# A change to a kernel

A Trainium2 kernel in raw Bass. Each change is traced through the code before it is run; then its result is given, and at the end why.

## The inputs

From the reference program:

~~~python
D_MODEL = 1024
BATCH = 1
SEQ = 256
DEPTH = 2
CONV_DIM = 512
CONV_WIDTH = 3
RET_HEADS = 4
RET_HEAD_DIM = 128
RET_DIM = RET_HEADS * RET_HEAD_DIM
GLA_HEADS = 4
GLA_KEY_HEAD_DIM = 64
GLA_VAL_HEAD_DIM = 128
GLA_KEY_DIM = GLA_HEADS * GLA_KEY_HEAD_DIM
GLA_VAL_DIM = GLA_HEADS * GLA_VAL_HEAD_DIM
GLA_GATE_RANK = 16
GLA_GATE_TAU = 16.0
N_BRANCHES = 3
CHUNK = 64
D_FF = (((8 * D_MODEL + 2) // 3 + 255) // 256) * 256
ROPE_BASE = 10000.0
EPS = 1e-6
IN_COLS = 3 * CONV_DIM + 4 * RET_DIM + 2 * GLA_KEY_DIM + 2 * GLA_VAL_DIM + GLA_GATE_RANK + N_BRANCHES * D_MODEL
GRID_W = 64
CTX_LEN = 256
CONV_K = 31
MLSTM_HEADS = 4
MLSTM_DIM = 1024
MLSTM_HEAD_DIM = MLSTM_DIM // MLSTM_HEADS
MLSTM_CHUNK = 64
M_INIT = -1e30
ATTN_HEADS = 8
ATTN_KV_HEADS = 2
ATTN_GROUP = ATTN_HEADS // ATTN_KV_HEADS
ATTN_HEAD_DIM = 64
ATTN_DIM = ATTN_HEADS * ATTN_HEAD_DIM
KV_DIM = ATTN_KV_HEADS * ATTN_HEAD_DIM
Q_BLOCK = 128
ROPE_THETA = 10000.0
D_FF_2 = 2816
FFN_CONV_K = 3
N_BRANCH = 3
def setup_inputs(seed=0):
    out = dict(first_inputs(seed))
    for name, value in second_inputs(seed + 1).items():
        if name != "x":
            out[name + "_2"] = value
    return out
def setup_inputs(seed=0):
    import zlib
    import numpy as np
    out = dict(_drawn_inputs(seed))
    spreads = {}
    factors = {'ada_b_2': 4.141,
     'norm1_w_2': 8.0,
     'norm2_w_2': 8.0,
     'branch_gate_b_2': 8.0,
     'conv_dw_b_2': 8.0,
     'conv_ln_w_2': 8.0,
     'conv_ln_b_2': 8.0,
     'mlstm_norm_w_2': 8.0,
     'q_norm_w_2': 8.0,
     'k_norm_w_2': 8.0,
     'ffn_conv_b_2': 8.0}
    for name, (base, spread) in spreads.items():
        noise = np.random.default_rng([zlib.crc32(name.encode()), seed]).standard_normal(out[name].shape)
        drawn = base * np.exp(spread * noise) if base else spread * noise
        out[name] = jnp.asarray(drawn.astype(out[name].dtype))
    for name, factor in factors.items():
        out[name] = (out[name] * factor).astype(out[name].dtype)
    return out
~~~

## The kernel

This version passes the check below. Parts that the changes do not touch are left out, as marked.

~~~python
import numpy as np
import concourse.bass as bass
from concourse import mybir
from concourse.alu_op_type import AluOpType as ALU
F32 = mybir.dt.float32
F32R = mybir.dt.float32r
I32 = mybir.dt.int32
ACT = mybir.ActivationFunctionType
AX_X = mybir.AxisListType.X
P = 128
D = 1024
KD = D // P
SEQ = 256
T2 = 2 * SEQ
X_PIECES = 4
CTX, LAT = (0, SEQ), (SEQ, T2)
DEPTH = 2
EPS = 1e-6
CONV = 512
RH, RD = 4, 128
# ... lines 21 to 25 left out
FF_HALF = NFF // 2
# ... lines 27 to 35 left out
UNIT = 8
RAW, SPLIT = 3, 4
# ... lines 38 to 41 left out
ADA_SLOTS = 6
# ... lines 43 to 150 left out
        for half in range(2):
# ... lines 152 to 227 left out
TILES = stream_tiles()
# ... lines 229 to 303 left out
        elif name in ("q_norm_w_2", "k_norm_w_2"):
# ... lines 305 to 315 left out
def constants():
# ... lines 317 to 342 left out
    half = RD // 2
    at("inv_freq")[:, 0] = np.tile((10000.0 ** (-np.arange(half, dtype=np.float32) / half)).astype(np.float32), 2)
    decay = np.zeros((P, RH, 3, P), np.float32)
    for h in range(RH):
        log_g = np.log(1.0 - 2.0 ** (-5.0 - h))
        for b, off in enumerate((0, P, 0)):
# ... lines 349 to 351 left out
    for i, m in enumerate(GLA_LEVELS):
# ... lines 353 to 355 left out
class Expect:
    def __init__(self, engine):
        self.engine, self.seen = engine, {}
    def need(self, sem, more=1):
        self.seen[sem.name] = self.seen.get(sem.name, 0) + more
        self.engine.wait_ge(sem, self.seen[sem.name])
    def later(self, sem, more):
        self.seen[sem.name] = self.seen.get(sem.name, 0) + more
        return self.seen[sem.name]
class Chain:
    def __init__(self, engine, sem):
        self.engine, self.sem, self.n = engine, sem, 0
    def do(self, instruction):
        instruction.then_inc(self.sem, 1)
        self.n += 1
        return self.n
    def settle(self, n=None):
# ... lines 373 to 379 stand in the diff
class Place:
    def __init__(self):
        self.first_out, self.first_block, self.outs = [], [], []
        self.bank, self.before, last_out = [], [], {}
        out = block = 0
        for t in TILES:
            self.first_out.append(out)
            self.first_block.append(block)
# ... lines 388 to 390 left out
            self.outs.append(n)
# ... lines 392 to 400 left out
            for i in range(out, out + n):
                at = pool[(pool.index(self.bank[-1]) + 1) % len(pool)] if i and self.bank[-1] in pool else pool[0]
# ... lines 403 to 420 left out
PLACE = Place()
FFN2_AT = [next(i for i, t in enumerate(TILES) if t.name == "fa" and t.layer == l) for l in range(DEPTH)]
def load_order():
# ... lines 424 to 430 left out
    for l in range(DEPTH):
# ... lines 432 to 441 left out
        for i in range(ADA_LAYER):
            first = at(4) if i % ADA_SLOTS == ADA_SLOTS - 1 else at(0)
# ... lines 444 to 446 left out
def mixer_stack_kernel(nc, stream, vectors, consts, decay, gla_masks, positions, x_in, ctx_in, out):
    names = set()
    class Region:
# ... lines 450 to 462 left out
        def part(self, size):
# ... lines 464 to 475 left out
    w_hi = sbuf.put("w_hi", [P, SPLIT, UNIT * P], F32R)
    w_lo = sbuf.put("w_lo", [P, SPLIT, UNIT * P], F32R)
    xs = sbuf.put("xs", [P, KD, T2])
    at_h_hi = sbuf.at
    at_h_lo = at_h_hi + 4 * KD * T2
    hl = sbuf.put("hl", [P, 2, KD, T2], F32R)
# ... lines 482 to 487 left out
    work = R0.view().put("work", [P, KD, T2])
# ... lines 489 to 587 left out
    hid2 = r.put("hid2", [P, 2, FF_HALF, T2], F32R)
    hid2_hi, hid2_lo = hid2[:, 0, :, :], hid2[:, 1, :, :]
# ... lines 590 to 593 left out
    ident, ones = c_("ident"), c_("ones")
# ... lines 595 to 606 left out
    banks = [nc.alloc_psum_tensor(f"bank{i}", [P, T2], F32) for i in range(8)]
    STAT, X = banks[2], banks[3:8]
    root_col, inv_col = sd[:, T2 - 8:T2 - 4], sd[:, T2 - 4:T2]
    token_bank = [X[0], X[1], X[3], X[4]]
    head_bank = [STAT, X[4]]
    o_rows = [X[4][:, 0:P], STAT[:, 0:P]]
    def change_row(k):
# ... lines 614 to 619 stand in the diff
    def sem(name):
        return nc.alloc_semaphore(name)
    raw_loaded = [sem(f"raw_loaded{i}") for i in range(RAW)]
    ada_loaded = [sem(f"ada_loaded{i}") for i in range(ADA_SLOTS)]
    ada_used = sem("ada_used")
    ada_rows_out = sem("ada_rows_out")
# ... lines 626 to 630 left out
    tile_done = sem("tile_done")
    tile_out = sem("tile_out")
    x_loaded = [sem(f"x_loaded{i}") for i in range(X_PIECES)]
    ctx_loaded, norm_loaded, vec_loaded, ones_loaded, cst_loaded, tables_loaded, stored = [
        sem(n) for n in ("ctx_loaded", "norm_loaded", "vec_loaded", "ones_loaded", "cst_loaded", "tables_loaded", "stored")]
    trig_args, trig_done = [
        sem(n) for n in ("trig_args", "trig_done")]
    eps_ready, half_ready, silu_c_ready = [
# ... lines 639 to 644 stand in the diff
        sem(n) for n in ("sq_ready", "stat_ready", "std_ready", "inv_ready", "inv_spread")]
    norm_rows, hi_done, h_ready = [
        sem(n) for n in ("norm_rows", "hi_done", "h_ready")]
    raw_hi, raw_ready = [
        sem(n) for n in ("raw_hi", "raw_ready")]
    rot_done, rot_used, qk_ready = [
        sem(n) for n in ("rot_done", "rot_used", "qk_ready")]
    score_done, ret_a_ready, ret_o_done, ret_o_out = [
        sem(n) for n in ("score_done", "ret_a_ready", "ret_o_done", "ret_o_out")]
    logit_done, logit_out, logit_ln = [
        sem(n) for n in ("logit_done", "logit_out", "logit_ln")]
    lev_diff, lev_exp, lev_rows, lev_done, lev_taken = [
        sem(n) for n in ("lev_diff", "lev_exp", "lev_rows", "lev_done", "lev_taken")]
    gla_o_done, gla_o_out = [
        sem(n) for n in ("gla_o_done", "gla_o_out")]
    conv_used = sem("conv_used")
    mean_done, centred = [
        sem(n) for n in ("mean_done", "centred")]
    y_rows, y_hi_done, y_ready = [
        sem(n) for n in ("y_rows", "y_hi_done", "y_ready")]
    merge_used, sum_ready, gate1_ready, ffg_ready = [
        sem(n) for n in ("merge_used", "sum_ready", "gate1_ready", "ffg_ready")]
    merged_rows, merged_hi, merged_ready = [
        sem(n) for n in ("merged_rows", "merged_hi", "merged_ready")]
    ff_rows, ff_hi, ff_ready = [
        sem(n) for n in ("ff_rows", "ff_hi", "ff_ready")]
    cin_used, cy_ready, ln_rows = [
        sem(n) for n in ("cin_used", "cy_ready", "ln_rows")]
    aq_scaled, aq_rot, aq_ready = [
        sem(n) for n in ("aq_scaled", "aq_rot", "aq_ready")]
    av_turned, av_out = [
        sem(n) for n in ("av_turned", "av_out")]
    a_score, a_neg, a_exp, a_prob = [
        sem(n) for n in ("a_score", "a_neg", "a_exp", "a_prob")]
    a_turned, a_pt, a_o_done, a_o_hi, a_o_out = [
        sem(n) for n in ("a_turned", "a_pt", "a_o_done", "a_o_hi", "a_o_out")]
    mg_turned, pre_ready, lsg_ln, lsg_ready = [
        sem(n) for n in ("mg_turned", "pre_ready", "lsg_ln", "lsg_ready")]
    fsum_done, gcol_ready, rows_turned, rows_ready, mx_split = [
        sem(n) for n in ("fsum_done", "gcol_ready", "rows_turned", "rows_ready", "mx_split")]
    m_score, m_score_out, mx_done = [
        sem(n) for n in ("m_score", "m_score_out", "mx_done")]
    w_arg, w_exp, w_ready, m_acc = [
        sem(n) for n in ("w_arg", "w_exp", "w_ready", "m_acc")]
    em_in, em_out, m_taken = [
        sem(n) for n in ("em_in", "em_out", "m_taken")]
    head_root, head_scaled, head_turned, head_lows = [
        sem(n) for n in ("head_root", "head_scaled", "head_turned", "head_low")]
    merge2_used = sem("merge2_used")
    fc_mid, fc_rows, fc_gate = [
        sem(n) for n in ("fc_mid", "fc_rows", "fc_gate")]
    ff2_rows, ff2_hi, ff2_ready = [
        sem(n) for n in ("ff2_rows", "ff2_hi", "ff2_ready")]
    dve_chain, act_chain = [
        sem(n) for n in ("dve_chain", "act_chain")]
# ... lines 700 to 714 left out
    with nc.Block() as block:
        @block.sync
        def _(sp):
# ... lines 718 to 723 left out
            for i in range(X_PIECES):
                tiles = slice(i * KD // X_PIECES, (i + 1) * KD // X_PIECES)
                sp.dma_start(xs[:, tiles, SEQ:T2], x_in[:, tiles, :]).then_inc(x_loaded[i], 16)
# ... lines 727 to 747 left out
            sp.dma_start(xs[:, :, 0:SEQ], ctx_in).then_inc(ctx_loaded, 16)
# ... lines 749 to 753 left out
            for k in range(KD):
                sp.wait_ge(tile_out, PLACE.first_out[len(TILES) - KD + k] + 1)
                sp.dma_start(out[:, k, :], xs[:, k, SEQ:T2]).then_inc(stored, 16)
            sp.wait_ge(stored, 16 * KD)
        @block.gpsimd
        def _(pool):
            step = RAW * SPLIT
            def low_part(unit, ordinal):
                pool.wait_ge(hi_ready, ordinal)
                half = UNIT * P // 2
# ... lines 764 to 773 left out
        def _(pe):
            E = Expect(pe)
            at = {"tile": 0, "unit": -1, "stat": 0, "rows": 0}
            def wait_unit(u):
                if u > at["unit"]:
                    pe.wait_ge(lo_ready, u + 1)
                    at["unit"] = u
            def bank_of(n):
                if PLACE.before[n]:
                    pe.wait_ge(tile_out, PLACE.before[n])
                return banks[PLACE.bank[n]]
            def product(x, c0, c1, count=1, fresh=None, late=None, more=1):
                for i_tile in range(count):
                    t, n, b = TILES[at["tile"]], PLACE.first_out[at["tile"]], PLACE.first_block[at["tile"]]
                    acc = bank_of(n)[:, c0:c1]
                    for k in range(t.k):
                        wait_unit((b + k) // UNIT)
                        slot, i = (b + k) // UNIT % SPLIT, (b + k) % UNIT
                        wh, wl = w_hi[:, slot, i * P:(i + 1) * P], w_lo[:, slot, i * P:(i + 1) * P]
# ... lines 793 to 799 left out
                        if k == t.k - 1:
                            last.then_inc(tile_done, 1)
# ... lines 802 to 804 left out
            def product_halves(x, c0, c1, count=1, fresh=None, more=1):
                for i_tile in range(count):
                    t, n, b = TILES[at["tile"]], PLACE.first_out[at["tile"]], PLACE.first_block[at["tile"]]
                    acc = bank_of(n)
                    def high(k):
                        w = w_hi[:, (b + k) // UNIT % SPLIT, (b + k) % UNIT * P:((b + k) % UNIT + 1) * P]
                        return nc.tensor.matmul(acc[:, :], w, x[:, :, k, c0:c1], start=k == 0, stop=k == t.k - 1)
                    def low(k):
                        w = w_lo[:, (b + k) // UNIT % SPLIT, (b + k) % UNIT * P:((b + k) % UNIT + 1) * P]
                        return nc.tensor.matmul(acc[:, 0:SEQ], w, x[:, 0, k, c0:c1], start=False, stop=False)
                    k0 = 0
                    while k0 < t.k:
                        wait_unit((b + k0) // UNIT)
                        k1 = min(t.k, k0 + (1 if fresh and i_tile == 0 else UNIT - (b + k0) % UNIT))
                        if fresh and i_tile == 0:
                            E.need(fresh, more)
                        if k0 == 0:
                            high(0)
                        for k in range(k0, k1):
                            last = low(k)
                        for k in range(max(k0, 1), k1):
                            last = high(k)
                        if k1 == t.k:
                            last.then_inc(tile_done, 1)
                        elif (b + k1) % UNIT == 0:
                            last.then_inc(unit_used, 1)
                        k0 = k1
                    at["tile"] += 1
# ... lines 833 to 849 stand in the diff
                            last = nc.tensor.matmul(acc[:, :], wh, x[:, :, k, c0:c1], start=k == 0, stop=k == KD - 1)
                            if k == 0:
                                last = nc.tensor.matmul(acc[:, 0:SEQ], wl, x[:, 0, k, c0:c1], start=False, stop=False)
                        else:
                            nc.tensor.matmul(acc[:, c0:c1], wh, x[:, 0, k, c0:c1], start=k == 0, stop=False)
                            nc.tensor.matmul(acc[:, c0:c1], wh, x[:, 1, k, c0:c1], start=False, stop=False)
                            last = nc.tensor.matmul(acc[:, c0:c1], wl, x[:, 0, k, c0:c1], start=False, stop=k == KD - 1)
                        if k == KD - 1:
                            last.then_inc(tile_done, 1)
                at["tile"] += count
            def values(first, count=1):
                for _ in range(count):
                    t, n, b = TILES[at["tile"]], PLACE.first_out[at["tile"]], PLACE.first_block[at["tile"]]
                    for i in range(PLACE.outs[at["tile"]]):
                        acc = bank_of(n + i)[:, 0:2 * P]
                        c = first + i * P
                        for k in range(t.k):
                            u, j = (b + 2 * k) // UNIT, (b + 2 * k) % UNIT
                            wait_unit(u)
                            wh, wl = w_hi[:, u % SPLIT, j * P:(j + 2) * P], w_lo[:, u % SPLIT, j * P:(j + 2) * P]
                            nc.tensor.matmul(acc, h_hi[:, k, c:c + P], wh, start=k == 0, stop=False)
                            nc.tensor.matmul(acc, h_hi[:, k, c:c + P], wl, start=False, stop=False)
                            last = nc.tensor.matmul(acc, h_lo[:, k, c:c + P], wh, start=False, stop=k == t.k - 1)
                        last.then_inc(tile_done, 1)
                    at["tile"] += 1
            def row_sum(i, n, row, c0, c1, weights=ones):
                E.need(sq_ready)
# ... lines 877 to 880 left out
                last = nc.tensor.matmul(STAT[:, c0:c1], weights, row, start=i == 0, stop=i == n - 1)
                if i == n - 1:
                    last.then_inc(stat_ready, 1)
            def token_sums(bank, row, c0, c1, first, last):
                for j in range(c0 // P, c1 // P):
                    done = nc.tensor.matmul(bank[:, j * P:(j + 1) * P], row[:, j * P:(j + 1) * P], ones,
                                            start=first and j == c0 // P, stop=last, skip_group_check=True)
                return done
            def stat_free():
                if at["stat"]:
                    E.need(std_ready)
                at["stat"] += 1
            def spread_inverse(bank, c0, c1):
                E.need(inv_ready)
                for j in range(c0 // P, c1 // P):
# ... lines 896 to 901 stand in the diff
                token_sums(STAT, work[:, 0, :], c0, c1, True, False)
                for k in range(KD - single, KD):
                    E.need(sq_tile, 1 if k > KD - single else KD - single + 1)
                    last = token_sums(STAT, work[:, k, :], c0, c1, False, k == KD - 1)
                last.then_inc(stat_ready, 1)
                spread_inverse(STAT, c0, c1)
            def row_squares(rows, c0, c1):
                for k in rows:
                    E.need(sq_ready)
                    last = token_sums(X[4], work[:, k, :], c0, c1, k == 0, k == KD - 1)
                if k == KD - 1:
                    last.then_inc(stat_ready, 1)
            def raw_rows(x, c0, c1, count):
                first = at["tile"]
                accs = [bank_of(PLACE.first_out[first + i]) for i in range(count)]
                for k in range(KD):
                    E.need(raw_ready)
                    for i, acc in enumerate(accs):
                        u = PLACE.first_block[first + i] // UNIT
                        wait_unit(u)
                        wh, wl = w_hi[:, u % SPLIT, k * P:(k + 1) * P], w_lo[:, u % SPLIT, k * P:(k + 1) * P]
                        nc.tensor.matmul(acc[:, c0:c1], wh, x[:, 0, k, c0:c1], start=k == 0, stop=False)
                        nc.tensor.matmul(acc[:, c0:c1], wh, x[:, 1, k, c0:c1], start=False, stop=False)
                        last = nc.tensor.matmul(acc[:, c0:c1], wl, x[:, 0, k, c0:c1], start=False, stop=k == KD - 1)
                        if k == KD - 1:
                            last.then_inc(tile_done, 1)
                    row_squares([k], SEQ, T2)
                at["tile"] += count
            def norm_sums(c0, c1, bank, units=(), spread_bank=None, spare=0):
                stat_free()
                keep_busy(bank, spare)
                for unit in units[:-3]:
                    modulation_unit(unit)
                for k in range(KD):
                    E.need(sq_ready)
                    last = token_sums(bank, work[:, k, :], c0, c1, k == 0, k == KD - 1)
                    if k % 2 and k // 2 < len(units[-3:]):
                        modulation_unit(units[-3:][k // 2])
                last.then_inc(stat_ready, 1)
                spread_inverse(spread_bank or bank, c0, c1)
            def projected(x, l, c0, fresh, next_norm, more=1):
                if l == DEPTH - 1:
                    first = 2 if fresh is merged_ready else 0
                    if first:
                        side_by_side(x, c0, T2, first, fresh, halves=True)
                    product_halves(x, c0, T2, KD - 1 - first, fresh=None if first else fresh, more=more)
# ... lines 948 to 955 stand in the diff
                pe.wait_ge(ada_loaded[slot], 16 * (unit // ADA_SLOTS + 1))
                if unit == 0:
                    pe.wait_ge(silu_c_ready, 1)
                if k == 0 and part >= 3:
                    pe.wait_ge(ada_rows_out, part - 2)
                for j in range(4):
                    last = nc.tensor.matmul(acc[32 * j:32 * j + 2, 0:ADA_COLS], silu_c[:, k, :], ada_raw[slot][:, j, :],
                                            start=k == 0, stop=k == KD - 1)
                last.then_inc(ada_used, 1)
            def turn_modulation(part):
                pe.wait_ge(ada_rows_out, part + 1)
                pe.wait_ge(gla_o_out, GH * (part // MODS + 1))
                if part:
                    pe.wait_ge(mod_ready, part)
                for j in range(2):
                    last = nc.tensor.transpose(X[4][:, j * P:(j + 1) * P], ada_rows[:, j * P:(j + 1) * P], ident)
# ... lines 972 to 978 left out
            c0, c1 = LAT
            for l in range(DEPTH):
# ... lines 981 to 998 left out
                outs = {}
                for step, i in mixer1(l):
# ... lines 1001 to 1008 left out
                    elif step == "diag" or step == "take":
# ... lines 1010 to 1012 left out
                        else:
                            pe.wait_ge(tile_out, outs["g"])
# ... lines 1015 to 1037 left out
                    elif step == "rot":
                        pe.wait_ge(tile_out, outs["r", i])
# ... lines 1040 to 1053 left out
                    elif step == "mix":
                        pe.wait_ge(tile_out, outs["rv"])
# ... lines 1056 to 1067 left out
                    elif step == "gout":
                        E.need(lev_taken)
                        pe.wait_ge(tile_out, outs["gv"])
# ... lines 1071 to 1093 left out
                last_rows_sum(c0, c1, SINGLE1)
                norm_sums(c0, c1, X[4], ADA_AT[l][MID1])
                modulation_at(l, PRE1)
                for t in range(NFF):
                    if t:
                        product_halves(hl, c0, c1, 2)
                    else:
                        side_by_side(hl, c0, c1, 2, h_ready, halves=True)
                    modulation_at(l, FFNS[t])
                product_halves(hid, 0, SEQ, 1, fresh=ff_ready)
                if l == DEPTH - 1:
                    pe.wait_ge(ctx_square_sum, 1)
                    nc.tensor.matmul(STAT[:, 0:SEQ], ones, work[:, 0, 0:SEQ], start=True, stop=True).then_inc(ctx_sum, 1)
# ... lines 1107 to 1110 left out
                last_rows_sum(c0, c1, SINGLE1)
            for l in range(DEPTH):
                c0 = 0 if l < DEPTH - 1 else SEQ
                cols = slice(c0, T2)
                if l == 0:
                    norm_sums(SEQ, T2, X[4], spread_bank=STAT, spare=4)
                    pe.wait_ge(ctx_ready, KD)
                pairs, before = att_pairs(l), att_before(l)
# ... lines 1119 to 1125 stand in the diff
                        product(hl, c0, T2, 2)
                    elif step in ("q", "gate"):
                        product(hl, c0, T2)
                    elif step in ("k", "v", "mg"):
                        product(hl, 0, T2)
                    elif step == "mk":
                        product(hl, 0, T2, 2)
# ... lines 1133 to 1150 left out
                    elif step == "vturn":
                        pe.wait_ge(tile_out, outs["v", 0])
# ... lines 1153 to 1155 left out
                    elif step == "gturn":
                        pe.wait_ge(tile_out, outs["mg", 0])
# ... lines 1158 to 1217 left out
                    elif (step, i) == ("ln", 1):
# ... lines 1219 to 1222 left out
                        last.then_inc(stat_ready, 1)
# ... lines 1224 to 1232 left out
                    elif step == "mscore":
                        n_head = l * MH + i
                        pe.wait_ge(tile_out, outs["mk", i])
# ... lines 1236 to 1253 left out
                    elif step == "acc":
                        h, d, n = i
                        n_head = l * MH + h
                        if n == 0 and d == 0:
                            pe.wait_ge(tile_out, outs["mv", h])
# ... lines 1259 to 1271 left out
                    elif step == "emturn":
                        E.need(rows_ready)
                        for d in range(2):
                            for q in range(c0 // P, 4):
                                last = nc.tensor.transpose(STAT[:, (4 * d + q) * MH:(4 * d + q + 1) * MH],
                                                           g_row[:, d, q * P:(q + 1) * P], ident[0:MH, 0:MH])
                        last.then_inc(em_in, 1)
                    elif step == "hout":
                        E.need(head_scaled)
                        if i == 0:
                            E.need(em_out)
                        for j in range(2):
                            for q in range(c0 // P, 4):
                                last = nc.tensor.transpose(head_bank[j][:, q * P:(q + 1) * P],
# ... lines 1286 to 1300 stand in the diff
            E = Expect(act)
            C = Chain(act, act_chain)
            at = {"tile": 0, "unit": 0}
            def split_through(u):
                while at["unit"] <= min(u, N_UNITS - 1):
                    n = at["unit"]
                    act.wait_ge(raw_loaded[n % RAW], 16 * (n // RAW + 1))
                    if n >= SPLIT:
                        kind, count = PLACE.free[n - SPLIT]
                        act.wait_ge(tile_done if kind == "tile" else unit_used, count)
                    nc.scalar.activation(w_hi[:, n % SPLIT, :], raw[:, n % RAW, :], ACT.Copy).then_inc(hi_ready, 1)
                    at["unit"] += 1
            def next_tile():
                i = at["tile"]
                first, t = PLACE.first_block[i], TILES[i]
                last = (first + t.k * t.wide - 1) // UNIT
                split_through(first // UNIT + SPLIT - 1 if t.wide == 2 else last + SPLIT - 1)
                at["tile"] += 1
                at["freed"] = last
                return PLACE.first_out[i]
            def split_freed(count=1):
                split_through(min(at["unit"] + count - 1, at["freed"] + SPLIT))
            def take(dst, c0, c1, func=ACT.Copy, scale=1.0, bias=0.0):
                n = next_tile()
                E.need(tile_done)
# ... lines 1326 to 1335 left out
            def square(k, src, c0, c1, done):
                nc.scalar.activation(work[:, k, c0:c1], src[:, k, c0:c1], ACT.Square).then_inc(done, 1)
# ... lines 1338 to 1356 left out
            def split_norm(c0, c1, units=()):
                for k in range(KD):
# ... lines 1359 to 1361 left out
                    nc.scalar.activation(h_hi[:, k, c0:c1], work[:, k, c0:c1], ACT.Copy).then_inc(hi_done, 1)
            def split_shifted(n, l, c0):
                for k in range(KD):
                    for i in range(c0 // SEQ, 2):
                        E.need(norm_rows)
                        part = slice(i * SEQ, (i + 1) * SEQ)
                        nc.scalar.activation(h_hi[:, k, part], work[:, k, part], ACT.Identity,
                                             bias=mod[:, l, 3 * n * KD + k, i:i + 1]).then_inc(hi_done, 1)
            def square_rows(with_ctx=False):
# ... lines 1371 to 1377 left out
                for f in range(KD - 1):
# ... lines 1379 to 1382 left out
                    if with_ctx and f == 0:
                        act.wait_ge(ctx_sum, 1)
                        nc.scalar.activation(sd[:, 0:SEQ], STAT[:, 0:SEQ], ACT.Sqrt, bias=eps[:, 0:1], scale=1.0 / D)\
# ... lines 1386 to 1393 left out
                E.need(tile_done)
                last = banks[PLACE.bank[n]][:, 0:SEQ]
                nc.scalar.activation(work[:, KD - 1, c0:c1], last, ACT.Square).then_inc(sq_tile, 1)
                nc.scalar.activation(mix[:, KD - 1, c0:c1], last, ACT.Copy).then_inc(tile_out, 1)
            def on_sum(rows, func, scale, done):
                n = next_tile()
                E.later(tile_done, 1)
                act.wait_ge(tile_out, n + 1)
                nc.scalar.activation(rows, rows, func, scale=scale).then_inc(done, 1)
            def square_update(c0, c1, next_norm):
                if next_norm:
                    nc.scalar.preload_act_table(ACT.Sqrt)
                outs = []
                for f in range(KD + 1):
# ... lines 1408 to 1414 stand in the diff
            E.need(eps_ready)
            c0, c1 = LAT
            def raw_high(k, l):
                nc.scalar.activation(y1_hi[:, k, :], xs[:, k, SEQ:T2], ACT.Copy, scale=v_("norm_mix_pre", l, k))\
                    .then_inc(raw_hi, 1)
            def split_rows(c0, c1, units):
                for k in range(KD):
                    if k in units:
                        split_through(units[k])
                    E.need(norm_rows)
                    nc.scalar.activation(h_hi[:, k, c0:c1], norm_row(k), ACT.Copy).then_inc(hi_done, 1)
            for l in range(DEPTH):
                first = PLACE.first_block[at["tile"]] // UNIT
                if l:
                    split_freed()
                    for k in range(KD):
                        E.need(x_ready)
                        raw_high(k, l)
                        square(k, xs, c0, c1, sq_ready)
                    token_roots(X[4], c0, c1)
                    split_through(first + 5)
                    split_rows(c0, c1, {2: first + 6, 5: first + 7})
# ... lines 1437 to 1454 left out
                def square_heads(o, i):
                    nc.scalar.activation(o_sq[:, i, :], o[:, 2 * i:2 * i + 2, :], ACT.Square).then_inc(sq_ready, 1)
                for step, i in mixer1(l):
# ... lines 1458 to 1461 left out
                    elif step == "r":
                        if i == l:
                            act.wait_ge(tile_out, PLACE.first_out[at["tile"]])
# ... lines 1465 to 1574 left out
            for l in range(DEPTH):
# ... lines 1576 to 1582 left out
                outs = {}
                for step, i in mixer2(l):
# ... lines 1585 to 1623 left out
                    elif step == "qsq":
                        a = c0 if i < AG else 0
                        act.wait_ge(tile_out, outs["q", i] if i < AG else outs["k", 0])
                        nc.scalar.activation(query_squares(i)[:, a:T2], aq[:, i, a:T2], ACT.Square).then_inc(sq_ready, 1)
# ... lines 1628 to 1663 left out
                    elif (step, i) == ("ln", 0):
                        E.need(centred)
                        for t in range(4):
                            nc.scalar.activation(cin[:, t // 2, t % 2, cols], cy[:, t, cols], ACT.Square)\
                                .then_inc(sq_ready, 1)
# ... lines 1669 to 1696 left out
                    elif step == "hsq":
                        nc.scalar.preload_act_table(ACT.Sqrt)
                        for n, q in enumerate([t for t in ORDER[1] if t >= c0 // P]):
# ... lines 1700 to 1708 left out
                            nc.scalar.activation(y2_hi[:, 2 * i + j, cols], smo[:, j, cols], ACT.Copy,
                                                 scale=half_w[:, l, 2 * i + j:2 * i + j + 1]).then_inc(y_hi_done, 1)
                    elif step == "row":
                        if i == 0:
                            act.wait_ge(tile_done, outs["gate", (2, KD - 1)])
# ... lines 1714 to 1720 stand in the diff
                    n0 = NFF * l + FF_HALF * half
                    gate_rows2 = []
                    for t in range(FF_HALF + 2):
                        if t < FF_HALF:
                            if t >= 2:
                                act.wait_ge(ff2_rows, n0 + t - 1)
                            for j in range(2):
                                n, i = next_tile(), j * NFF + half * FF_HALF + t
                                E.need(tile_done)
                                if l < DEPTH - 1:
                                    rows = banks[PLACE.bank[n]][:, :]
                                else:
                                    E.need(sum_ready)
                                    rows = banks[SUMS_G[t % len(SUMS_G)] if j else SUM_A][:, 0:SEQ]
# ... lines 1735 to 1738 left out
                        if 1 <= t <= FF_HALF:
                            E.need(fc_rows)
                            nc.scalar.activation(gate_rows2[t - 1], fc[:, (t - 1) % 2, 1, cols], ACT.Silu)\
                                .then_inc(fc_gate, 1)
                        if t >= 2:
# ... lines 1744 to 1750 stand in the diff
            C = Chain(dve, dve_chain)
            V = nc.vector
            MUL, ADD, SUB = ALU.mult, ALU.add, ALU.subtract
            def inverse_root(c0, c1, roots=sd):
                E.need(std_ready)
                C.do(V.reciprocal(roots[:, c0:c1], roots[:, c0:c1]))
                C.settle()
            def token_inverses(c0, c1):
                E.need(std_ready)
                cols = slice(c0 // P, c1 // P)
                V.reciprocal(inv_col[:, cols], root_col[:, cols]).then_inc(inv_ready, 1)
                E.need(inv_spread)
            def norm1(name, l):
                c0, c1 = LAT
                token_inverses(c0, c1)
                for k in range(KD + 2):
                    if k < KD:
                        V.scalar_tensor_tensor(work[:, k, c0:c1], xs[:, k, c0:c1], v_(name, l, k), X[4][:, c0:c1],
                                               MUL, MUL).then_inc(norm_rows, 1)
                    if k >= 2:
                        E.need(hi_done)
                        V.tensor_tensor(h_lo[:, k - 2, c0:c1], work[:, k - 2, c0:c1], h_hi[:, k - 2, c0:c1], SUB)\
                            .then_inc(h_ready, 1)
            def add_square(k, c0, c1, single=SINGLE1):
                E.need(sq_tile)
                if k > 1:
                    C.settle(added[0])
                if k:
                    total = work[:, 0, c0:c1] if k == 1 else STAT[:, c0:c1]
                    dst = STAT[:, c0:c1] if k < KD - 1 - single else work[:, 0, c0:c1]
                    last = V.tensor_tensor(dst, total, work[:, k, c0:c1], ADD)
                    if k < KD - 1 - single:
                        added[0] = C.do(last)
                    else:
                        last.then_inc(sq_ready, 1)
# ... lines 1786 to 1788 left out
            def add_halves(dst):
                n = E.later(tile_out, 1) - 1
                dve.wait_ge(tile_done, n + 1)
                V.reduce_sum(dst, both_halves(banks[PLACE.bank[n]]), AX_X).then_inc(tile_out, 1)
# ... lines 1793 to 1838 left out
            def scaled(dst, scale=1.0):
                n = E.later(tile_out, 1) - 1
                dve.wait_ge(tile_done, n + 1)
# ... lines 1842 to 1844 left out
            def mixer_norm(l):
# ... lines 1846 to 1852 left out
                for k in range(KD + 2):
# ... lines 1854 to 1857 left out
                    if k >= 2:
                        E.need(hi_done)
                        V.tensor_tensor(h_lo[:, k - 2, c0:c1], norm_row(k - 2), h_hi[:, k - 2, c0:c1], SUB)\
                            .then_inc(h_ready, 1)
                    if 4 <= k < KD:
                        dve.wait_ge(h_ready, 2 * KD * l + k - 3)
                    if k < KD:
                        V.scalar_tensor_tensor(norm_row(k), xs[:, k, c0:c1], v_("norm_mix_pre", l, k), X[4][:, c0:c1],
                                               MUL, MUL).then_inc(norm_rows, 1)
                assert not tiles
            def add_normed(name, l):
# ... lines 1869 to 1884 left out
                if name == "norm_ffn_post" and l < DEPTH - 1:
                    for k in range(KD + 1):
# ... lines 1887 to 1891 left out
                        if k < KD:
                            C.settle()
                            V.tensor_tensor(xs[:, k, c0:c1], change_row(k), xs[:, k, c0:c1], ADD).then_inc(x_ready, 1)
# ... lines 1895 to 1930 left out
            def take_modulation(part):
                dve.wait_ge(ada_used, KD * (part + 1))
                V.tensor_copy(ada_rows, X[1 + part % 3][:, 0:ADA_COLS]).then_inc(ada_rows_out, 1)
            def add_modulation(part):
                l, i = part // MODS, part % MODS * KD
                dve.wait_ge(ada_turned, part + 1)
# ... lines 1937 to 1952 left out
            for l in range(DEPTH):
# ... lines 1954 to 1959 left out
                outs = {}
# ... lines 1961 to 1979 left out
                for step, i in mixer1(l):
# ... lines 1981 to 2003 left out
                    elif step == "rot":
                        dve.wait_ge(tile_out, outs["r", i])
# ... lines 2006 to 2011 left out
                        V.tensor_tensor(rq_raw[:, i, :, :], X[0][:, :].rearrange("p (a n) -> p a n", a=2),
                                        sin1[:, :].unsqueeze(1).to_broadcast(both), MUL).then_inc(rot_used, 1)
# ... lines 2014 to 2051 left out
                    elif step == "conv":
                        if i == 0:
                            C.do(V.memset(zrow[:, 0:2], 0.0))
                        dve.wait_ge(tile_out, outs["c", i])
# ... lines 2056 to 2081 left out
                    elif step == "norm":
                        dve.wait_ge(tile_out, outs["rg"])
# ... lines 2084 to 2086 left out
                def merged_low(f):
                    E.need(merged_hi)
                    V.scalar_tensor_tensor(y1_lo[:, f, :], mix[:, f, SEQ:T2], 0.5, y1_hi[:, f, :], MUL, SUB)\
                        .then_inc(merged_ready, 1)
# ... lines 2091 to 2139 left out
                        modulation_at(l, FFNS[t])
                add_normed("norm_ffn_post", l)
            dve.wait_ge(mod_ready, MODS * DEPTH)
            def norm2(n, l, c0):
                token_inverses(c0, T2)
                streams = [(i, slice(i * SEQ, (i + 1) * SEQ)) for i in range(c0 // SEQ, 2)]
# ... lines 2146 to 2153 stand in the diff
                            last = V.scalar_tensor_tensor(h_lo[:, k - 1, part], work[:, k - 1, part],
                                                          mod[:, l, 3 * n * KD + k - 1, i:i + 1], h_hi[:, k - 1, part],
                                                          ADD, SUB)
                        last.then_inc(h_ready, 1)
            def add_gated(part_of_mod, l, c0, first_tile, next_norm):
# ... lines 2159 to 2164 stand in the diff
                        if l == DEPTH - 1 and f == KD - 1:
                            acc = slice(SEQ, T2)
                        stream = i if l < DEPTH - 1 else 1
                        part = slice(stream * SEQ, (stream + 1) * SEQ)
                        last = V.scalar_tensor_tensor(xs[:, f, part], banks[PLACE.bank[n]][:, acc],
                                                      mod[:, l, part_of_mod * KD + f, stream:stream + 1], xs[:, f, part], MUL, ADD)
# ... lines 2171 to 2181 stand in the diff
            dve.wait_ge(x_ready, 2 * KD * DEPTH)
            tapped = {}
            for l in range(DEPTH):
                c0 = 0 if l < DEPTH - 1 else SEQ
                cols = slice(c0, T2)
                first, ns = c0 // SEQ, 2 - c0 // SEQ
# ... lines 2188 to 2197 left out
                outs = {}
                COUNT = {"c": 2, "q": 1, "k": 1, "v": 1, "mg": 1, "mq": 2, "mk": 2, "mv": 4, "mo": 2, "gate": 1, "branch": 1}
                for step, i in mixer2(l):
                    if step in COUNT:
                        outs[step, i] = E.later(tile_out, COUNT[step])
                    elif step == "glu":
                        for j in range(2):
                            dve.wait_ge(tile_out, outs["c", i + j])
# ... lines 2206 to 2317 left out
                    elif (step, i) == ("ln", 2):
                        token_inverses(c0, T2)
                        for t in range(4):
                            V.tensor_tensor(cy[:, t, cols], cy[:, t, cols], STAT[:, cols], MUL).then_inc(ln_rows, 1)
# ... lines 2322 to 2326 left out
                    elif step == "merge":
                        b, f = i
                        dve.wait_ge(tile_out, outs["branch", i])
# ... lines 2330 to 2367 left out
                    elif step == "fin":
# ... lines 2369 to 2377 left out
                        bank, col, rows = token_bank[t], fin_col[:, t:t + 1], hacc[:, t, :]
# ... lines 2379 to 2397 left out
                    elif step == "hout":
                        dve.wait_ge(tile_out, outs["mo", i])
# ... lines 2400 to 2408 left out
                    elif step == "row":
                        E.need(merged_hi)
                        V.tensor_tensor(h_lo[:, i, cols], mix[:, i, cols], h_hi[:, i, cols], SUB).then_inc(merged_ready, 1)
                add_gated(2, l, c0, FFN2_AT[l] - KD, True)
                norm2(1, l, c0)
                dve.wait_ge(h_ready, KD * (DEPTH * 2 + 2 * l + 2))
                for half in range(2):
                    first_tile = FFN2_AT[l] + half * (2 * FF_HALF + KD)
                    gate_rows2 = []
                    for t in range(FF_HALF + 2):
                        if t < FF_HALF:
                            b = t % 2
                            for j in range(2):
# ... lines 2422 to 2424 left out
                                else:
                                    rows = banks[SUMS_G[t % len(SUMS_G)] if j else SUM_A][:, 0:SEQ]
                                    n = E.later(tile_out, 1) - 1
                                    dve.wait_ge(tile_done, n + 1)
# ... lines 2429 to 2448 left out
                        if t >= 2:
# ... lines 2450 to 2453 left out
                            else:
                                last.then_inc(ff2_ready, 1)
# ... lines 2456 to 2480 left out
~~~

## The check

Each version is built for the chip and then run in the instruction-level simulator with its race detector on. The run must end, and the outputs must be finite and agree with the reference within bounds. A version can fail by a data race, a semaphore race, a deadlock, NaN or inf, wrong values, a read of memory that it has not written, or a refusal by the build. The simulator fills memory that was never written with NaN and refuses most reads of bytes that still belong to an earlier tile.

## Change 1, to the kernel above

~~~diff
--- before.py
+++ after.py
@@ -373,7 +373,8 @@
         self.engine.wait_ge(self.sem, self.n if n is None else n)
 FEW, MANY, WITH_STAT, THREE = [0, 1], [0, 1, 3, 4, 5, 6, 7], [0, 1, 2], [0, 1, 3]
 SUM_A, SUMS_G = 4, [5, 6, 7]
-SINGLE1, SINGLE2 = 1, 3
+SINGLE1, SINGLES2 = 1, (1, 3)
+HI_BEFORE2 = 4 * KD
 MIX_RAW_BANKS = 0, 1, 3, 5
 MIX_RAW_LAST = [t for t in TILES if t.name in ("gq", "gk") and t.layer == DEPTH - 1]
 MIX_RAW = 5
@@ -614,6 +615,10 @@
         return banks[MIX_RAW_BANKS[3]][:, k % 2 * SEQ:(k % 2 + 1) * SEQ]
     def norm_row(k):
         return X[k % 2][:, k // 2 % 2 * SEQ:(k // 2 % 2 + 1) * SEQ]
+    def stream_bank(l, n, i):
+        if i == 0 or l == DEPTH - 1 and n == 1:
+            return STAT
+        return banks[PLACE.bank[PLACE.first_out[FFN2_AT[l] + 3]]] if n else X[4]
     def ctx_row(k):
         return X[k % 4][:, 0:SEQ]
     half_sum = STAT[:, 0:SEQ]
@@ -639,6 +644,7 @@
         sem(n) for n in ("eps_ready", "half_ready", "silu_c_ready")]
     x_ready = sem("x_ready")
     sq_tile = sem("sq_tile")
+    last_ctx_row = sem("last_ctx_row")
     ctx_squares, ctx_square_sum, ctx_sum, ctx_root, ctx_rows, ctx_hi, ctx_ready = [
         sem(n) for n in ("ctx_squares", "ctx_square_sum", "ctx_sum", "ctx_root", "ctx_rows", "ctx_hi", "ctx_ready")]
     sq_ready, stat_ready, std_ready, inv_ready, inv_spread = [
@@ -833,17 +839,30 @@
             def keep_busy(acc, count):
                 for _ in range(count):
                     nc.tensor.matmul(acc[:, 0:2 * P], ident, cst[:, 0:2 * P], start=True, stop=True)
-            def side_by_side(x, c0, c1, count, fresh, halves=False, spare=0):
+            def side_by_side(x, c0, c1, count, fresh, halves=False, spare=0, high=None):
                 first = at["tile"]
                 assert all(PLACE.first_block[first + i] % UNIT == 0 and TILES[first + i].k == KD for i in range(count))
                 accs = [bank_of(PLACE.first_out[first + i]) for i in range(count)]
                 keep_busy(accs[0], spare)
                 for k in range(KD):
+                    if high:
+                        pe.wait_ge(hi_done, high[0] + high[1] * (k + 1))
+                        for i, acc in enumerate(accs):
+                            u = PLACE.first_block[first + i] // UNIT
+                            wait_unit(u)
+                            wh, wl = w_hi[:, u % SPLIT, k * P:(k + 1) * P], w_lo[:, u % SPLIT, k * P:(k + 1) * P]
+                            nc.tensor.matmul(acc[:, c0:c1], wh, x[:, 0, k, c0:c1], start=k == 0, stop=False)
+                            nc.tensor.matmul(acc[:, c0:c1], wl, x[:, 0, k, c0:c1], start=False, stop=False)
                     E.need(fresh)
                     for i, acc in enumerate(accs):
                         u = PLACE.first_block[first + i] // UNIT
                         wait_unit(u)
                         wh, wl = w_hi[:, u % SPLIT, k * P:(k + 1) * P], w_lo[:, u % SPLIT, k * P:(k + 1) * P]
+                        if high:
+                            last = nc.tensor.matmul(acc[:, c0:c1], wh, x[:, 1, k, c0:c1], start=False, stop=k == KD - 1)
+                            if k == KD - 1:
+                                last.then_inc(tile_done, 1)
+                            continue
                         if halves:
                             if k:
                                 nc.tensor.matmul(acc[:, 0:SEQ], wl, x[:, 0, k, c0:c1], start=False, stop=False)
@@ -896,6 +915,22 @@
                     last = nc.tensor.matmul(bank[:, j * P:(j + 1) * P], inv_col[:, j:j + 1].to_broadcast([P, P]), ident,
                                             start=True, stop=True)
                 last.then_inc(inv_spread, 1)
+            def spread_streams(l, n):
+                E.need(inv_ready)
+                for i, part in enumerate((CTX, LAT)):
+                    for j in range(part[0] // P, part[1] // P):
+                        last = nc.tensor.matmul(stream_bank(l, n, i)[:, j * P:(j + 1) * P],
+                                                inv_col[:, j:j + 1].to_broadcast([P, P]), ident, start=True, stop=True)
+                    last.then_inc(inv_spread, 1)
+            def both_streams_sum(l, n):
+                E.need(sq_ready)
+                stat_free()
+                token_sums(STAT, work[:, 0, :], 0, T2, True, False)
+                for i, part in enumerate((CTX, LAT)):
+                    E.need(sq_tile, 1 if i else KD)
+                    last = token_sums(STAT, work[:, KD - 1, :], *part, False, True)
+                last.then_inc(stat_ready, 1)
+                spread_streams(l, n)
             def last_rows_sum(c0, c1, single):
                 E.need(sq_ready)
                 stat_free()
@@ -948,8 +983,10 @@
                     product(x, c0, T2)
                 else:
                     product(x, c0, T2, KD, fresh=fresh, more=more)
-                if next_norm:
-                    last_rows_sum(c0, T2, SINGLE2)
+                if next_norm and c0 == 0:
+                    both_streams_sum(*next_norm)
+                elif next_norm:
+                    last_rows_sum(c0, T2, SINGLES2[l])
             def modulation_unit(unit):
                 part, k, slot = unit // KD, unit % KD, unit % ADA_SLOTS
                 acc = X[1 + part % 3]
@@ -1119,7 +1156,8 @@
                 outs = {}
                 for step, i in mixer2(l):
                     if (step, i) == ("c", 0):
-                        side_by_side(hl, c0, T2, 3, h_ready, spare=5 if l else 3)
+                        side_by_side(hl, c0, T2, 3, h_ready, spare=2,
+                                     high=(HI_BEFORE2 + 3 * KD, 2) if l else (HI_BEFORE2, 1))
                     elif (step, i) == ("c", 1):
                         product(hl, c0, T2)
                     elif step in ("c", "mq", "mo"):
@@ -1286,15 +1324,16 @@
                                                            hacc[:, q, j * P:(j + 1) * P], ident)
                             last.then_inc(head_turned, 1)
                     outs[step, i] = PLACE.first_out[at["tile"]]
-                projected(hl, l, c0, merged_ready, True)
+                projected(hl, l, c0, merged_ready, (l, 1))
                 for half in range(2):
                     E.seen[tile_out.name] = PLACE.first_out[at["tile"]]
                     together = 0 if half else 3
                     if together:
                         side_by_side(hl, c0, T2, together, h_ready, halves=l == DEPTH - 1,
-                                     spare=3 if l == DEPTH - 1 else 5)
+                                     spare=3 if l == DEPTH - 1 else 2,
+                                     high=None if l == DEPTH - 1 else (HI_BEFORE2 + KD, 2))
                     (product_halves if l == DEPTH - 1 else product)(hl, c0, T2, 2 * FF_HALF - together)
-                    projected(hid2, l, c0, tile_out if l < DEPTH - 1 else ff2_ready, half == 1 and l < DEPTH - 1,
+                    projected(hid2, l, c0, tile_out if l < DEPTH - 1 else ff2_ready, (l + 1, 0) if half == 1 and l < DEPTH - 1 else None,
                               2 if l < DEPTH - 1 else 1)
         @block.scalar
         def _(act):
@@ -1408,7 +1447,12 @@
                     if f < KD:
                         outs.append(next_tile())
                         E.later(tile_done, 1)
-                    if next_norm and f:
+                    if next_norm and f == KD and c0 == 0:
+                        act.wait_ge(last_ctx_row, next_norm)
+                        square(f - 1, xs, *CTX, sq_tile)
+                        act.wait_ge(tile_out, outs[f - 1] + 1)
+                        square(f - 1, xs, *LAT, sq_tile)
+                    elif next_norm and f:
                         act.wait_ge(tile_out, outs[f - 1] + 1)
                         square(f - 1, xs, c0, c1, sq_tile)
             nc.scalar.preload_act_table(ACT.Sqrt)
@@ -1714,7 +1758,7 @@
                         E.need(merged_rows)
                         nc.scalar.activation(h_hi[:, i, cols], mix[:, i, cols], ACT.Copy).then_inc(merged_hi, 1)
                     outs[step, i] = E.seen.get(tile_done.name, 0)
-                square_update(c0, T2, True)
+                square_update(c0, T2, 1)
                 token_roots(STAT, c0, T2)
                 split_shifted(1, l, c0)
                 for half in range(2):
@@ -1744,7 +1788,7 @@
                             E.need(ff2_rows)
                             nc.scalar.activation(hid2_hi[:, t - 2, cols], gate_rows2[t - 2], ACT.Copy)\
                                 .then_inc(ff2_hi, 1)
-                    square_update(c0, T2, half == 1 and l < DEPTH - 1)
+                    square_update(c0, T2, 2 if half == 1 and l < DEPTH - 1 else 0)
         @block.vector
         def _(dve):
             E = Expect(dve)
@@ -2146,8 +2190,11 @@
                 for k in range(KD + 1):
                     if k < KD:
                         for i, part in streams:
+                            if k == 0 and c0 == 0 and i:
+                                E.need(inv_spread)
+                            inverse = X[4] if (l, n, c0) == (0, 0, SEQ) else stream_bank(l, n, i)
                             V.scalar_tensor_tensor(work[:, k, part], xs[:, k, part], gain[:, n, k, i:i + 1],
-                                                   STAT[:, part], MUL, MUL).then_inc(norm_rows, 1)
+                                                   inverse[:, part], MUL, MUL).then_inc(norm_rows, 1)
                     if k:
                         for i, part in streams:
                             E.need(hi_done)
@@ -2159,6 +2206,8 @@
                 for f in range(KD):
                     n = PLACE.first_out[first_tile + f]
                     E.later(tile_out, 1)
+                    if next_norm and c0 == 0 and f:
+                        add_square(f - 1, c0, T2, SINGLES2[l])
                     dve.wait_ge(tile_done, n + 1)
                     for i in range(1 if l == DEPTH - 1 and f == KD - 1 else 2):
                         acc = slice(i * SEQ, (i + 1) * SEQ)
@@ -2171,11 +2220,13 @@
                         if l == DEPTH - 1 and i == 0 and f < KD - 1:
                             C.do(last)
                             C.settle()
+                        if next_norm and c0 == 0 and i == 0 and f == KD - 1:
+                            last.then_inc(last_ctx_row, 1)
                     last.then_inc(tile_out, 1)
-                    if next_norm and 2 <= f < KD - SINGLE2 + 2:
-                        add_square(f - 2, c0, T2, SINGLE2)
+                    if next_norm and c0 and 2 <= f < KD - SINGLES2[l] + 2:
+                        add_square(f - 2, c0, T2, SINGLES2[l])
                 if next_norm:
-                    E.later(sq_tile, SINGLE2)
+                    E.later(sq_tile, SINGLES2[l] if c0 else 2)
                 dve.wait_ge(tile_out, n + 1)
             dve.wait_ge(half_ready, 1)
             dve.wait_ge(ctx_loaded, 16)
~~~

### Trace

1. Hunks in order.
- `SINGLE2` becomes `SINGLES2 = (1, 3)`; `HI_BEFORE2 = 4 * KD` = 32.
- `stream_bank(l, n, i)` names the PSUM bank of a stream's inverse: STAT, X[4] or an FFN tile's bank.
- New semaphore `last_ctx_row`.
- `side_by_side` gains `high`: hi products start on `hi_done`, low products on `fresh`.
- PE gains `spread_streams` (two `inv_spread` increments) and `both_streams_sum`.
- `projected` takes a `(l, n)` pair and chooses between the two sums.
- mixer2 "c", 0 passes `high` and spare 2; the FFN caller likewise, except at l == DEPTH - 1.
- ACT `square_update` splits the last row into CTX and LAT.
- `norm2` reads its inverse from a chosen bank and waits a second `inv_spread`.
- `add_gated` calls `add_square` a trip earlier and increments `last_ctx_row`.

2. Running sum, c0 = 0 (layer 0). Do `add_square` trips match single = 1? Calls are f = 1..7, so k = 0..6. k = 0 only consumes `sq_tile`; k = 1 writes STAT = work[0] + work[1]; k = 5 still has k < 6 and goes to STAT; k = 6 writes work[0] and increments `sq_ready`. Row 7 is left for PE. `both_streams_sum` waits `sq_ready` before its first write to STAT, so the DVE read of STAT has finished. This closes.

3. `sq_tile` counts. ACT gives 7 increments for rows 0..6, then one CTX and one LAT: 9. DVE takes 7 by `add_square` plus `E.later(sq_tile, 2)`: 9. PE takes KD = 8, then 1: 9. The value 8 includes row 7's CTX half, so PE reads it after its write. For layer 1, singles = 3: DVE runs k = 0..4 (5) and later 3, total 8; PE takes 6 + 1 + 1 = 8. They agree.

4. `last_ctx_row`. At f = 7, i = 0 DVE increments it on the xs CTX write; ACT waits 1 for `square_update(c0, T2, 1)` and 2 for the second call at half 1. Layer 0 runs `add_gated` with a following norm twice, so values 1 and 2 are reached. LAT waits `tile_out` as before. The `C.do(last)` branch needs l == DEPTH - 1, so no instruction gets both increments. This closes.

5. `token_sums` flags. STAT's first product has start at j = 0 only and clears bits across the bank; the other three blocks then overwrite, and row 7 adds with start False. The Trainium skill (PSUM) says a matmul without `first_mm` overwrites where the bit is clear and adds where it is set. The sums are right.

6. `high` thresholds. Mixer 1 uses two norms of 8 rows per layer, 32 in all, which agrees with `KD * (DEPTH * 2 + ...)` on `h_ready`. Layer 0, n = 0 splits LAT only: thresholds 33, 36, 40 for k = 0, 3, 7. Layer 0, n = 1 has two parts per row: base 40, thresholds 42..56. Layer 1, n = 0: base 56 = 32 + 24, thresholds 58..72. In each, ACT emits rows in order and both parts of row k precede the threshold. CTX at layer 0 is covered by `pe.wait_ge(ctx_ready, KD)`. The three products per k are hi by wh, hi by wl, lo by wh, with one start and one stop. This closes.

7. `inv_spread` counts. `spread_streams` increments twice. `norm2` takes one in `token_inverses` and, at k = 0 with c0 = 0 and i = 1, a second before reading LAT. With c0 = SEQ, `spread_inverse` increments once and the second wait is skipped. The counts agree.

8. Bank of the inverse, two-stream norms. `spread_streams` and `norm2` both use `stream_bank`: (0, 1) gives STAT and the bank of `FFN2_AT[0] + 3`; (1, 0) gives STAT and X[4]. The first three FFN tiles run together and consume all eight `h_ready`, so the fourth tile reaches its bank after DVE's reads. The l = 1, n = 1 case gives STAT for i = 1, matching `spread_inverse(STAT, c0, c1)`. These agree.

9. Remaining case: layer 0, n = 0, LAT only. The producer is unchanged: `norm_sums(SEQ, T2, X[4], spread_bank=STAT, spare=4)`. Inside, `token_sums(bank, ...)` puts the sums in X[4], and `spread_inverse(spread_bank or bank, c0, c1)` writes the inverse to STAT[:, 256:512]. The reader is now `inverse = X[4] if (l, n, c0) == (0, 0, SEQ) else stream_bank(l, n, i)`. Does some line place the inverse in X[4]? No printed line does: the spread loop targets only `bank[:, j * P:(j + 1) * P]` with bank = STAT. Before the change the operand was `STAT[:, part]`, which matched.

10. Is the call with (0, 0, SEQ) made? Its line is left out, but this PE call spans SEQ to T2 only and CTX has its own `ctx_ready` path; the branch in `norm2` names that very triple. Even had the branch not been taken, `stream_bank(0, 0, 1)` has i = 1, l = 0, n = 0 and gives X[4] too. Both arms read the wrong bank.

11. What is read? `token_sums` computes row.T by ones, so X[4][p, j*128 + m] is the sum of squares of token j*128 + p, equal along the columns. `norm2` needs, at every partition, the inverse root for the column's token. It gets an unrooted sum over about 1024 features, for a token chosen by feature partition. With rows of order 1 the factor is near 1000 where about 1 is due. Every LAT row entering layer 0's second mixer is wrong.

12. Is that read also unordered or unwritten? Columns 256:512 of X[4] were written by PE before `stat_ready`; ACT's roots, `std_ready`, `inv_ready` and `inv_spread` follow, so the read is ordered and finite. Could the "c" products overwrite X[4] meanwhile? Their pool assignment is left out; nothing printed shows bank 7 there.

13. Does the error become non-finite first? Huge gate values could overflow an exponential, but the mLSTM gate, `emturn` consumer and clamp lines are left out. Attention normalises q and k, and the convolution branch is normalised, so the printed lines show a large finite error rather than NaN.

14. Forecast: the counters, thresholds and two-stream banks close. The certain fault is `norm2` at (0, 0, SEQ) taking X[4], which holds sums of squares, while the inverse sits in STAT. It occurs on every schedule and should emerge as wrong values, with overflow as the chief alternative.

Verdict before the run: it gives wrong values (chance of passing: 4 in 100).

### Result

The version produced NaN or inf.

~~~text
NonfiniteError: dt.float32@bank2_set:[[512, 128], [1, 32]]_acted has 345 nonfinite elements, 8.4228515625%
~~~

## Trying a fix

Step 9 found it: `norm2` takes `X[4]`, not STAT, at (0, 0, SEQ). The message names `bank2`, STAT: 345 of 128 × 32 = 4096 elements, 8.42%. `emturn` fills 2 × 4 × 4 = 32 such columns; likely a left-out exponential overflowed there on gates from the wrong rows.

~~~diff
--- before.py
+++ after.py
@@ -2193,5 +2193,5 @@
                             if k == 0 and c0 == 0 and i:
                                 E.need(inv_spread)
-                            inverse = X[4] if (l, n, c0) == (0, 0, SEQ) else stream_bank(l, n, i)
+                            inverse = STAT if (l, n, c0) == (0, 0, SEQ) else stream_bank(l, n, i)
                             V.scalar_tensor_tensor(work[:, k, part], xs[:, k, part], gain[:, n, k, i:i + 1],
                                                    inverse[:, part], MUL, MUL).then_inc(norm_rows, 1)
~~~

`norm_sums` spreads the layer 0 inverse into STAT[:, 256:512] and `token_inverses` waits for `inv_spread`, so the patched operand is the right one and is ordered, as before the change. The two-stream norms keep `stream_bank`. No count or space moves. The residual risk is a second fault hidden until now, such as a bank that the earlier `high` products reach through left-out pool lines; the closed counts make that unlikely. Chance of passing: 91 in 100.

The patched version passed the check.

The run confirms that reading `STAT` at (0, 0, SEQ) removes the non-finite values and the wrong rows behind them; the patched version was not run on a chip. It does not show which instruction overflowed: the try calls the exponential likely because its line is left out. The patch cures the fault. It takes back one operand's bank, and the `high` products and two-stream sums remain. The other printed place to mend is the `norm_sums` call for that norm: without `spread_bank=STAT` its inverse would go to X[4], where the changed reader looks. That version was not run.

## Why change 1 failed

The deciding rule comes from the code: the reader of an inverse must name the bank where the spread put it. `norm_sums` for layer 0's first norm was left as it was, with `spread_bank=STAT`. Before the change `norm2` read `STAT[:, part]` in every call, and the printed spreads for it all went to STAT. A chip would be harmed too, since the arithmetic is wrong on any schedule.

The trace in hindsight. Steps 9 to 11 reached the cause, but step 13 misjudged its outcome: "the printed lines show a large finite error rather than NaN". It named an overflow from huge gate values, set it aside because those lines are left out, and leaned on the branches that renormalise: q, k and the convolution. The mLSTM gates are not shown among them: "mg" is `product(hl, 0, T2)` straight from the misscaled rows, and `emturn` sends `g_row` into `STAT` and then increments `em_in`, in a mixer whose semaphores include `w_exp` and `lsg_ln`.

With the factor near 1000 that step 11 gives, an exponent argument can easily pass about 88, where fp32 overflows, so non-finite values deserved first place. The step treated the unseen clamp as if it favoured a finite result. The ACT line on those columns is left out, so the exact operation could not be read.

The counts of steps 2, 3, 4 and 7 hold, and the patched version passed with them untouched. Step 14 repeats step 13's ranking.

To carry over. When the reader or the writer of a value is moved to another PSUM bank, match the two for every call. If a scale factor is wrong by hundreds, follow it into unnormalised gate products and exponentials before forecasting finite values.
